# Top-k threshold search on the Vector engine: unrolled bit search with a precomputed bit table and a running candidate

A Trainium2 kernel in raw Bass, reviewed for correctness before it was run.

## The reference

~~~python
import math
import jax, jax.numpy as jnp
from jax import lax
import numpy as np
D_MODEL = 1024
BATCH = 1
SEQ = 1024
DEPTH = 2
DEC_BATCH = 1
DEC_SEQ = 64
PAST_LEN = 1024
CHUNK = 64
D_MIX = D_MODEL
A_WIDTH = D_MIX // 2
A_BLOCKS = 8
A_BLOCK_W = A_WIDTH // A_BLOCKS
CONV_W = 4
LRU_C = 8.0
B_HEAD_DIM = 64
B_WIDTH = D_MIX // 4
B_HEADS = B_WIDTH // B_HEAD_DIM
IDX_HEADS = 8
IDX_DIM = 32
TOPK_MAX = 256
C_HALF = 32
C_HEAD_DIM = 2 * C_HALF
C_WIDTH = D_MIX // 4
C_HEADS = C_WIDTH // C_HEAD_DIM
Q_BLOCK = 128
EPS = 1e-6
IN_SIZES = (A_WIDTH, A_WIDTH, B_WIDTH, B_WIDTH, B_WIDTH, B_WIDTH, IDX_HEADS * IDX_DIM, IDX_DIM, IDX_HEADS,
            C_WIDTH, C_WIDTH, C_WIDTH, C_WIDTH)
D_IN = sum(IN_SIZES)
kernel_name = 'hybrid_rglru_dsa_diffattn_stream_step'
def rmsnorm(x, g):
    xf = x.astype(jnp.float32)
    y = xf * lax.rsqrt(jnp.mean(xf * xf, axis=-1, keepdims=True) + EPS)
    return (y * g.astype(jnp.float32)).astype(x.dtype)
def causal_conv(xb, buf, w, b):
    L = xb.shape[1]
    xp = jnp.concatenate([buf, xb], axis=1)
    out = b
    for j in range(CONV_W):
        out = out + xp[:, j:j + L] * w[j]
    return out, xp[:, L:]
def rg_lru(x, h0, rw, rb, iw, ib, lam):
    B, L, _ = x.shape
    xb = x.reshape(B, L, A_BLOCKS, A_BLOCK_W)
    r = jax.nn.sigmoid((jnp.einsum('blnd,nde->blne', xb, rw).reshape(B, L, A_WIDTH) + rb).astype(jnp.float32))
    i = jax.nn.sigmoid((jnp.einsum('blnd,nde->blne', xb, iw).reshape(B, L, A_WIDTH) + ib).astype(jnp.float32))
    log_a = -LRU_C * r * jax.nn.softplus(-lam.astype(jnp.float32))
    a = jnp.exp(log_a)
    mult = jnp.sqrt(-jnp.expm1(2.0 * log_a))
    u = mult * (i * x.astype(jnp.float32))
    u = u.at[:, 0].add(a[:, 0] * h0.astype(jnp.float32))
    def combine(c1, c2):
        a1, b1 = c1
        a2, b2 = c2
        return a1 * a2, a2 * b1 + b2
    _, h = lax.associative_scan(combine, (a, u), axis=1)
    return h.astype(x.dtype), h[:, -1].astype(x.dtype)
def sweep_query_blocks(block_fn, q_arrays):
    Lq = q_arrays[0].shape[1]
    qb = Q_BLOCK if Lq % Q_BLOCK == 0 else Lq
    nb = Lq // qb
    def to_blocks(a):
        return jnp.moveaxis(a.reshape(a.shape[0], nb, qb, *a.shape[2:]), 1, 0)
    starts = jnp.arange(nb, dtype=jnp.int32) * qb
    out = lax.map(lambda args: block_fn(*args), (starts, *[to_blocks(a) for a in q_arrays]))
    out = jnp.moveaxis(out, 0, 1)
    return out.reshape(out.shape[0], Lq, *out.shape[3:])
def chunk_mask(start, qb, past_len, Lk):
    qpos = past_len + start + jnp.arange(qb, dtype=jnp.int32)
    kpos = jnp.arange(Lk, dtype=jnp.int32)
    return (kpos[None, :] // CHUNK) <= (qpos[:, None] // CHUNK)
def dsa_block(start, q, qi, w, k, v, kidx, past_len, topk):
    qb, Lk = q.shape[1], k.shape[1]
    mask = chunk_mask(start, qb, past_len, Lk)
    s_idx = jax.nn.relu(jnp.einsum('bqhd,bkd->bqhk', qi, kidx) * (IDX_DIM ** -0.5))
    score = jnp.einsum('bqhk,bqh->bqk', s_idx, w).astype(jnp.float32) * (IDX_HEADS ** -0.5)
    score = jnp.where(mask[None], score, -jnp.inf)
    top_val, top_idx = lax.top_k(score, topk)
    valid = jnp.isfinite(top_val)
    k_sel = jax.vmap(lambda kb, ib: kb[ib])(k, top_idx)
    v_sel = jax.vmap(lambda vb, ib: vb[ib])(v, top_idx)
    s = jnp.einsum('bqhd,bqkhd->bqhk', q, k_sel).astype(jnp.float32) * (B_HEAD_DIM ** -0.5)
    s = jnp.where(valid[:, :, None, :], s, -jnp.inf)
    p = jax.nn.softmax(s, axis=-1).astype(v.dtype)
    return jnp.einsum('bqhk,bqkhd->bqhd', p, v_sel)
def diff_block(start, q, k, v, past_len, lam, lam_init, subln):
    qb, Lk = q.shape[1], k.shape[1]
    mask = chunk_mask(start, qb, past_len, Lk)
    s = jnp.einsum('bqhid,bkhid->bhiqk', q, k).astype(jnp.float32) * (C_HALF ** -0.5)
    s = jnp.where(mask, s, -jnp.inf)
    p = jax.nn.softmax(s, axis=-1)
    attn = (p[:, :, 0] - lam * p[:, :, 1]).astype(v.dtype)
    o = jnp.einsum('bhqk,bkhe->bqhe', attn, v)
    return rmsnorm(o, subln) * (1.0 - lam_init)
def layer(x, p, conv_buf, h0, past, lam_init):
    B, L, _ = x.shape
    past_bk, past_bv, past_bki, past_ck, past_cv = past
    past_len = past_bk.shape[1]
    xn = rmsnorm(x, p['norm_pre'])
    proj = jnp.einsum('bld,de->ble', xn, p['w_in'])
    offs = np.cumsum(IN_SIZES)[:-1].tolist()
    (a_x, a_g, b_q, b_k, b_v, b_g, b_iq, b_ik, b_iw, c_q, c_k, c_v, c_g) = jnp.split(proj, offs, axis=-1)
    a_c, new_buf = causal_conv(a_x, conv_buf, p['a_conv_w'], p['a_conv_b'])
    a_h, h_last = rg_lru(a_c, h0, p['a_rg_w'], p['a_rg_b'], p['a_in_w'], p['a_in_b'], p['a_lambda'])
    y_a = a_h * jax.nn.silu(a_g)
    bq = b_q.reshape(B, L, B_HEADS, B_HEAD_DIM)
    bk = b_k.reshape(B, L, B_HEADS, B_HEAD_DIM)
    bv = b_v.reshape(B, L, B_HEADS, B_HEAD_DIM)
    biq = b_iq.reshape(B, L, IDX_HEADS, IDX_DIM)
    bk_all = jnp.concatenate([past_bk, bk], axis=1)
    bv_all = jnp.concatenate([past_bv, bv], axis=1)
    bki_all = jnp.concatenate([past_bki, b_ik], axis=1)
    topk = min(TOPK_MAX, bk_all.shape[1] // 4)
    y_b = sweep_query_blocks(
        lambda s, q, qi, w: dsa_block(s, q, qi, w, bk_all, bv_all, bki_all, past_len, topk),
        (bq, biq, b_iw))
    y_b = y_b.reshape(B, L, B_WIDTH) * jax.nn.silu(b_g)
    cq = c_q.reshape(B, L, C_HEADS, 2, C_HALF)
    ck = c_k.reshape(B, L, C_HEADS, C_HEAD_DIM)
    cv = c_v.reshape(B, L, C_HEADS, C_HEAD_DIM)
    Lk = past_len + L
    ck_all = jnp.concatenate([past_ck, ck], axis=1).reshape(B, Lk, C_HEADS, 2, C_HALF)
    cv_all = jnp.concatenate([past_cv, cv], axis=1)
    f32 = jnp.float32
    lam = (jnp.exp(jnp.sum(p['c_lam_q1'].astype(f32) * p['c_lam_k1'].astype(f32)))
           - jnp.exp(jnp.sum(p['c_lam_q2'].astype(f32) * p['c_lam_k2'].astype(f32))) + lam_init)
    y_c = sweep_query_blocks(
        lambda s, q: diff_block(s, q, ck_all, cv_all, past_len, lam, lam_init, p['c_subln']),
        (cq,))
    y_c = y_c.reshape(B, L, C_WIDTH) * jax.nn.silu(c_g)
    mix = jnp.einsum('ble,ed->bld', jnp.concatenate([y_a, y_b, y_c], axis=-1), p['w_out'])
    x = x + rmsnorm(mix, p['norm_post'])
    return x, (new_buf, h_last, bk, bv, b_ik, ck, cv)
def setup_inputs(seed: int = 0) -> dict:
    key = jax.random.key(seed)
    ks = jax.random.split(key, 32)
    nrm = jax.random.normal
    u = jax.random.uniform(ks[19], (DEPTH, A_WIDTH), minval=0.9, maxval=0.999)
    a0 = u ** (1.0 / LRU_C)
    return {
        'x_prompt': nrm(ks[0], (BATCH, SEQ, D_MODEL), jnp.float32),
        'x_sample': nrm(ks[1], (DEC_BATCH, DEC_SEQ, D_MODEL), jnp.float32),
        'cache_a_conv': nrm(ks[2], (DEPTH, DEC_BATCH, CONV_W - 1, A_WIDTH), jnp.float32),
        'state_a_h': 0.5 * nrm(ks[3], (DEPTH, DEC_BATCH, A_WIDTH), jnp.float32),
        'cache_b_k': nrm(ks[4], (DEPTH, DEC_BATCH, PAST_LEN, B_HEADS, B_HEAD_DIM), jnp.float32),
        'cache_b_v': nrm(ks[5], (DEPTH, DEC_BATCH, PAST_LEN, B_HEADS, B_HEAD_DIM), jnp.float32),
        'cache_b_kidx': nrm(ks[6], (DEPTH, DEC_BATCH, PAST_LEN, IDX_DIM), jnp.float32),
        'cache_c_k': nrm(ks[7], (DEPTH, DEC_BATCH, PAST_LEN, C_HEADS, C_HEAD_DIM), jnp.float32),
        'cache_c_v': nrm(ks[8], (DEPTH, DEC_BATCH, PAST_LEN, C_HEADS, C_HEAD_DIM), jnp.float32),
        'norm_pre': 1.0 + 0.05 * nrm(ks[9], (DEPTH, D_MODEL), jnp.float32),
        'norm_post': 1.0 + 0.05 * nrm(ks[10], (DEPTH, D_MODEL), jnp.float32),
        'w_in': nrm(ks[11], (DEPTH, D_MODEL, D_IN), jnp.float32) * D_MODEL ** -0.5,
        'w_out': nrm(ks[12], (DEPTH, D_MIX, D_MODEL), jnp.float32) * D_MIX ** -0.5,
        'a_conv_w': nrm(ks[13], (DEPTH, CONV_W, A_WIDTH), jnp.float32) * CONV_W ** -0.5,
        'a_conv_b': 0.01 * nrm(ks[14], (DEPTH, A_WIDTH), jnp.float32),
        'a_rg_w': nrm(ks[15], (DEPTH, A_BLOCKS, A_BLOCK_W, A_BLOCK_W), jnp.float32) * A_BLOCK_W ** -0.5,
        'a_rg_b': 0.01 * nrm(ks[16], (DEPTH, A_WIDTH), jnp.float32),
        'a_in_w': nrm(ks[17], (DEPTH, A_BLOCKS, A_BLOCK_W, A_BLOCK_W), jnp.float32) * A_BLOCK_W ** -0.5,
        'a_in_b': 0.01 * nrm(ks[18], (DEPTH, A_WIDTH), jnp.float32),
        'a_lambda': jnp.log(a0) - jnp.log1p(-a0),
        'c_lam_q1': 0.1 * nrm(ks[20], (DEPTH, C_HALF), jnp.float32),
        'c_lam_k1': 0.1 * nrm(ks[21], (DEPTH, C_HALF), jnp.float32),
        'c_lam_q2': 0.1 * nrm(ks[22], (DEPTH, C_HALF), jnp.float32),
        'c_lam_k2': 0.1 * nrm(ks[23], (DEPTH, C_HALF), jnp.float32),
        'c_subln': 1.0 + 0.05 * nrm(ks[24], (DEPTH, C_HEAD_DIM), jnp.float32),
    }
def reference(x_prompt, x_sample, cache_a_conv, state_a_h, cache_b_k, cache_b_v, cache_b_kidx, cache_c_k, cache_c_v,
              norm_pre, norm_post, w_in, w_out, a_conv_w, a_conv_b, a_rg_w, a_rg_b, a_in_w, a_in_b, a_lambda,
              c_lam_q1, c_lam_k1, c_lam_q2, c_lam_k2, c_subln):
    Bp = x_prompt.shape[0]
    dt = x_prompt.dtype
    empty_past = (jnp.zeros((Bp, 0, B_HEADS, B_HEAD_DIM), dt), jnp.zeros((Bp, 0, B_HEADS, B_HEAD_DIM), dt),
                  jnp.zeros((Bp, 0, IDX_DIM), dt),
                  jnp.zeros((Bp, 0, C_HEADS, C_HEAD_DIM), dt), jnp.zeros((Bp, 0, C_HEADS, C_HEAD_DIM), dt))
    zero_buf = jnp.zeros((Bp, CONV_W - 1, A_WIDTH), dt)
    zero_h = jnp.zeros((Bp, A_WIDTH), dt)
    xp, xs = x_prompt, x_sample
    p_st, s_st = [], []
    for l in range(DEPTH):
        p = {'norm_pre': norm_pre[l], 'norm_post': norm_post[l], 'w_in': w_in[l], 'w_out': w_out[l],
             'a_conv_w': a_conv_w[l], 'a_conv_b': a_conv_b[l], 'a_rg_w': a_rg_w[l], 'a_rg_b': a_rg_b[l],
             'a_in_w': a_in_w[l], 'a_in_b': a_in_b[l], 'a_lambda': a_lambda[l],
             'c_lam_q1': c_lam_q1[l], 'c_lam_k1': c_lam_k1[l], 'c_lam_q2': c_lam_q2[l], 'c_lam_k2': c_lam_k2[l],
             'c_subln': c_subln[l]}
        lam_init = 0.8 - 0.6 * math.exp(-0.3 * l)
        xp, st_p = layer(xp, p, zero_buf, zero_h, empty_past, lam_init)
        xs, st_s = layer(xs, p, cache_a_conv[l], state_a_h[l],
                         (cache_b_k[l], cache_b_v[l], cache_b_kidx[l], cache_c_k[l], cache_c_v[l]), lam_init)
        p_st.append(st_p)
        s_st.append(st_s)
    def stk(states, j):
        return jnp.stack([s[j] for s in states], axis=0)
    return (xp, xs,
            stk(p_st, 0), stk(p_st, 1), stk(p_st, 2), stk(p_st, 3), stk(p_st, 4), stk(p_st, 5), stk(p_st, 6),
            stk(s_st, 0), stk(s_st, 1), stk(s_st, 2), stk(s_st, 3), stk(s_st, 4), stk(s_st, 5), stk(s_st, 6))
_drawn_inputs = setup_inputs
def setup_inputs(seed=0):
    import zlib
    import numpy as np
    out = dict(_drawn_inputs(seed))
    spreads = {}
    factors = {'a_rg_b': 22.824,
     'a_in_b': 8.0,
     'c_lam_q2': 5.686,
     'c_lam_k2': 4.76,
     'c_lam_q1': 3.532,
     'c_lam_k1': 5.679}
    for name, (base, spread) in spreads.items():
        noise = np.random.default_rng([zlib.crc32(name.encode()), seed]).standard_normal(out[name].shape)
        drawn = base * np.exp(spread * noise) if base else spread * noise
        out[name] = __import__('jax').numpy.asarray(drawn.astype(out[name].dtype))
    for name, factor in factors.items():
        out[name] = (out[name] * factor).astype(out[name].dtype)
    return out
~~~

## The kernel before

This version passed the check below.

Parts that the change does not touch are left out, as marked.

~~~python
import concourse.bass as bass
from concourse import mybir
from contextlib import ExitStack
DEPTH = 2
P = 128
DM = 1024
KT = DM // P
NPR, NSA = 1024, 64
N = NPR + NSA
NT = 9
SAMPLE = NT - 1
PAST = 1024
AW = 512
AJ = AW // P
TAPS = 4
AXW = (TAPS - 1) + NPR + (TAPS - 1) + NSA
ACW = AXW - (TAPS - 1)
AS0 = NPR + TAPS - 1
HB, DB = 4, 64
HC, DC = 4, 64
CHALF = 32
HI, DI = 8, 32
TOPK = 256
EPS = 1e-6
LRU_C = 8.0
BW = 256
UW = 256
BANK = 512
LOWEST = -3.4028234663852886e38
MASKED = -1e30
UNITS = ["iq", "ik", "ax0", "ax1", "ck", "cq", "ag0", "ag1", "bk", "bq", "bv", "bg", "cv", "cg"]
RING = 2
C_CONVW, C_CONVB, C_RB, C_IB, C_LAM, C_BUF, C_H0 = 0, 16, 20, 24, 28, 32, 44
C_GPRE, C_INIT, C_LAMV, C_SUB = 48, 56, 58, 58 + 4 * CHALF
C_N = C_SUB + DC
# ... lines 36 to 44 left out
TOKENS = [(0, 384), (384, 384), (768, 320)]
FBANKS = 4
GATE = [(0, 364), (364, 364), (728, 363)]
TMG = [(0, 2), (2, 4), (4, 6), (6, 8), (8, 9)]
GATES_AT = [3, 5, 7, 9]
ROOT_AT = 14
SCORED = [t for t in range(NT) if width(t) > TOPK]
# ... lines 52 to 55 left out
SCW = _at
IXW = SCW // 2 + N
ORDER = [2, SAMPLE, 3, 0, 1, 4, 5, 6, 7]
BITS = 31
SPLITS = [6, 2, BITS - 8]
FIRST_PROJ = 3
BACKLOG = 4
YTR = 2
def schedule():
    units = [(t, kind, h) for t in ORDER for kind in "CB" for h in range(4)]
    steps = []
    per = 8
    waiting = []
    finish = []
# ... lines 70 to 77 left out
    for i, (t, kind, h) in enumerate(units):
# ... lines 79 to 81 left out
        fill = []
        if i >= per * (ORDER.index(SAMPLE) + 1) + FIRST_PROJ and (kind == "C" or len(waiting) > BACKLOG):
            fill = some_proj()
        steps += nxt[:1]
# ... lines 86 to 95 left out
        steps += groups[1:]
        if i % per == YTR and i >= per:
            steps.append(("ytr", i // per - 1))
            waiting += [(i // per - 1, q) for q in range(4)]
    steps.append(("pv", len(units) - 1))
    steps += [("rows", n) for n in finish]
# ... lines 102 to 154 left out
ATT, STEPS = schedule()
FRONT = front()
MAPS = [s for s in STEPS if s[0] == "qk"]
SLOT = {k: n for n, k in enumerate(MAPS)}
RINGJOB = {k: n for n, k in enumerate([("fm",) + s[1:4] if s[0] == "mm" else s for s in FRONT
                                       if s[0] in ("ga", "tm") or (s[0] == "mm" and s[4] == 0)])}
XJOB = {k: n for n, k in enumerate([s for s in FRONT if s[0] in ("xt", "iw", "iqs", "ix", "ixr")])}
UNIT_END = {u: ("fm", u, 1, 2) for u in UNITS[:10]} | {u: ("tm", u, len(TMG) - 1) for u in UNITS[10:]}
UNIT_END["ik"] = ("fm", "ik", 0, 2)
TJOB = {k: n for n, k in enumerate([s for s in STEPS if s[0] in ("tr", "ytr")])}
def groups_of(i):
    return -(-(-(-width(ATT[i][0]) // P)) // 4)
def build(nc, x0, w_in, acst, gate_w, npost, w_out, ckT, kidxT, vcache,
          y, o_k, o_ik, o_v, o_conv, o_h):
    f32, bf16, i32, u16 = mybir.dt.float32, mybir.dt.bfloat16, mybir.dt.int32, mybir.dt.uint16
    ALU = mybir.AluOpType
    ACT = mybir.ActivationFunctionType
    X = mybir.AxisListType.X
    ctx = ExitStack()
    with ctx:
        f32r = mybir.dt.float32r
        room = [nc.sbuf_base]
        def region(name, cols):
            at = (room[0] + 31) // 32 * 32
            room[0] = at + 4 * cols
            return nc.alloc_sbuf_tensor_at(name, [P, cols], f32, offset=at), at
        def rounded(name, cols, at):
            return nc.alloc_sbuf_tensor_at(name, [P, cols], f32r, offset=at)
        def sb(name, cols, dt=f32):
            at = (room[0] + 31) // 32 * 32
            room[0] = at + cols * (2 if dt == bf16 else 4)
            return nc.alloc_sbuf_tensor_at(name, [P, cols], dt, offset=at)
        r_xn, at_xn = region("r_xn", KT * N)
        r_qk, at_qk = region("r_qk", 8 * N)
        r_vg, at_vg = region("r_vg", NT * DM)
        r_ax, at_ax = region("r_ax", AJ * AXW)
        r_ag, at_ag = region("r_ag", AJ * N)
        r_ix, at_ix = region("r_ix", IXW)
        r_sc, at_sc = region("r_sc", SCW)
        r_w, at_w = region("r_w", RING * KT * UW)
        r_res, at_res = region("r_res", DM)
        gpost = sb("gpost", DM)
        xres = sb("xres", DM)
        cst = sb("cst", C_N)
        ident = sb("ident", P)
        diagm = sb("diagm", P, bf16)
        chunk = sb("chunk", P, bf16)
        mhalf = sb("mhalf", HC)
        selh = rounded("selh", P, (room[0] + 31) // 32 * 32)
        sell = rounded("sell", P, (room[0] + 31) // 32 * 32 + 4 * P)
        room[0] = (room[0] + 31) // 32 * 32 + 8 * P
        sm = sb("sm", 256)
        smi = sb("smi", 32, i32)
        xnT = r_xn[:, :].rearrange("p (k n) -> p k n", k=KT)
        kTc = r_xn[:, 0:4 * PAST].rearrange("p (c n) -> p c n", c=4)
        vc = r_xn[:, 4 * PAST:8 * PAST].rearrange("p (k n) -> p k n", k=8)
        wo = r_xn[:, 0:KT * DM].rearrange("p (k n) -> p k n", k=KT)
        qk = r_qk[:, :].rearrange("p (c n) -> p c n", c=8)
        QK0 = {"ck": 0, "cq": 2, "bk": 4, "bq": 6}
        vg = r_vg[:, :].rearrange("p (t n) -> p t n", t=NT)
        VG0 = {"bv": 0, "bg": 1, "cv": 2, "cg": 3}
        xt = [r_vg[:, t * DM:(t + 1) * DM] for t in range(NT)]
        xsq = r_qk[:, 4 * N:4 * N + DM]
        rl = [r_vg[:, b * N:(b + 1) * N] for b in range(2)]
        ac = [r_vg[:, j * ACW:(j + 1) * ACW] for j in range(AJ)]
        tw = [r_vg[:, (AJ + j) * ACW:(AJ + j + 1) * ACW] for j in range(AJ)]
        tall = r_vg[:, AJ * ACW:2 * AJ * ACW]
        ax = [r_ax[:, j * AXW:(j + 1) * AXW] for j in range(AJ)]
        yTb = r_ax[:, 0:4 * N].rearrange("p (c n) -> p c n", c=4)
        ag = r_ag[:, :].rearrange("p (j n) -> p j n", j=AJ)
        iks = rounded("iks", N, at_ix)
        ikcs = rounded("ikcs", PAST, at_ix + 4 * N)
        ikf = r_ix[:, N + PAST:2 * N + PAST]
        ikc = r_sc[:, SCW - PAST:SCW]
        iwT = r_sc[0:HI, SCW - PAST - N:SCW - PAST]
        iqs = [rounded("iqs%d" % b, HI * P, at_vg + 4 * (2 * N + b * HI * P)) for b in range(2)]
        iqp = [rounded("iq_" + b, 2 * N, at_qk + 4 * n * 2 * N) for n, b in enumerate(("hi", "lo"))]
        iq3 = [a[:, :].rearrange("p (c n) -> p c n", c=2) for a in iqp]
        iqs4 = [a[:, :].rearrange("p (g c n) -> p g c n", g=4, c=2) for a in iqs]
        qpc = r_ix[:, SCW // 2:SCW // 2 + 8 * P].rearrange("p (h m c n) -> p h m c n", h=2, m=2, c=2)
        qpb = r_sc[:, 4 * N:4 * N + 4 * P].rearrange("p (h c n) -> p h c n", h=2, c=2)
        ixh = r_ix[:, :].bitcast(bf16)
        unsel = {t: ixh[:, SC0[t]:SC0[t] + width(t)] for t in SCORED}
        eqs = ixh[:, SCW:SCW + N]
        eqn = r_ix[:, :].bitcast(u16)[:, SCW + N:SCW + 2 * N]
        sc = {t: r_sc[:, SC0[t]:SC0[t] + width(t)] for t in SCORED}
        ex = [r_sc[:, b * N:(b + 1) * N] for b in range(4)]
        ring = [r_w[:, b * KT * UW:(b + 1) * KT * UW].rearrange("p (k n) -> p k n", k=KT) for b in range(RING)]
        pT = [r_w[:, b * NT * P:(b + 1) * NT * P].rearrange("p (k n) -> p k n", k=NT) for b in range(2)]
        yt = [r_w[:, 2 * NT * P + b * 512:2 * NT * P + (b + 1) * 512] for b in range(2)]
        ysq = r_w[:, 2 * NT * P + 1024:2 * NT * P + 1024 + DC]
        mixsq = r_w[:, :].bitcast(bf16)[:, 2 * (2 * NT * P + 1024 + DC):2 * (2 * NT * P + 1024 + DC) + DM]
        mixsq2 = mixsq.rearrange("p (s b) -> p s b", s=2)
        wg = r_res[:, :].rearrange("p (j g n) -> p j g n", j=AJ, g=2)
        res = r_res
        res2, gpost2 = (a[:, :].rearrange("p (s b) -> p s b", s=2) for a in (r_res, gpost))
        ssx, rsx = sm[:, 0:NT], sm[:, 16:16 + NT]
        iw = sm[:, 32:32 + NT * HI].rearrange("p (t h) -> p t h", t=NT)
        cnt, need = sm[:, 104:111], sm[:, 112:119]
        bitf = sm[:, 120:121]
        sp4, nsp8 = sm[:, 124:128], sm[:, 220:224]
        spt = sm[:, 128:144].rearrange("p (a j) -> p a j", a=4)
        lams = sm[:, 144:148]
        nlam = sm[:, 148:149]
        negm = sm[:, 152:156]
        den = sm[:, 156:160]
        rden = sm[:, 160:164]
        mixc = sm[:, 164:166]
        msc, rsc = sm[:, 168:172], sm[:, 172:176]
        sso, rso = sm[:, 176:178], sm[:, 178:180]
        hl = sm[:, 184:192].rearrange("p (j g) -> p j g", j=AJ)
        cvl = sm[:, 192:216].rearrange("p (j g c) -> p j g c", j=AJ, g=2)
        lamp = sm[:, 216:217]
        v, smask, cb, kb = smi[:, 0:7], smi[:, 7:14], smi[:, 14:21], smi[:, 21:28]
        bitv = smi[:, 28:29]
        lamjunk = sb("lamjunk", CHALF)
        sub2 = sb("sub2", DC)
        ps = ctx.enter_context(nc.psum_tensor("ps", [P, 8 * BANK], f32))
        slot_ap = [ps[:, 0:3 * BANK], ps[:, 3 * BANK:6 * BANK]]
        tbank = ps[:, 6 * BANK:7 * BANK]
        obank = ps[:, 7 * BANK:7 * BANK + DC]
        mixb = ps[:, 2 * BANK:4 * BANK].rearrange("p (s b) -> p s b", s=2)
        SEMS = []
        def sem(name):
            s = ctx.enter_context(nc.semaphore(name))
            SEMS.append(s)
            return s
        ring_filled = [sem("ring_filled%d" % b) for b in range(FBANKS)]
        ring_drained = [sem("ring_drained%d" % b) for b in range(FBANKS)]
        x_filled = [sem("x_filled0"), sem("x_filled1")]
        x_drained = [sem("x_drained0"), sem("x_drained1")]
        filled = [sem("filled_a"), sem("filled_b")]
        drained = [sem("drained_a"), sem("drained_b")]
        t_filled, t_drained = sem("t_filled"), sem("t_drained")
        o_filled, o_drained = sem("o_filled"), sem("o_drained")
        mix_filled, mix_drained = sem("mix_filled"), sem("mix_drained")
        x_in = [sem("x_in%d" % t) for t in range(NT)]
        cst_in, wg_zero, wg_in = sem("cst_in"), sem("wg_zero"), sem("wg_in")
        w_ready = [sem("w_ready0"), sem("w_ready1")]
        ikc_in = sem("ikc_in")
        ss_ready, rs_ready, xs_ready = sem("ss_ready"), sem("rs_ready"), sem("xs_ready")
        rl_used = sem("rl_used")
        pads = sem("pads")
        conv_done, cvl_done = sem("conv_done"), sem("cvl_done")
        sp_e, sp_ready = sem("sp_e"), sem("sp_ready")
        dve_step, pool_step = sem("dve_step"), sem("pool_step")
        tanh_ready, ez_ready, ez1_ready = sem("tanh_ready"), sem("ez_ready"), sem("ez1_ready")
        ikf_ready, high_ready, kc_high, kc_low = sem("ikf_ready"), sem("high_ready"), sem("kc_high"), sem("kc_low")
        kn_low = sem("kn_low")
        qc_ready, qb_ready, qp_zero = sem("qc_ready"), sem("qb_ready"), sem("qp_zero")
        decay_done, gx_done = sem("decay_done"), sem("gx_done")
        m2_ready, root_ready = sem("m2_ready"), sem("root_ready")
        u_ready, h_ready, ya_ready = sem("u_ready"), sem("h_ready"), sem("ya_ready")
        hl_ready = sem("hl_ready")
        sel_ready = sem("sel_ready")
        lam_s, lam_e, lam_ready = sem("lam_s"), sem("lam_e"), sem("lam_ready")
        negm_ready, comb_ready = sem("negm_ready"), sem("comb_ready")
        yh_ready, y_ready = sem("yh_ready"), sem("y_ready")
        yT_ready = sem("yT_ready")
        sso_ready, rso_ready, res_ready = sem("sso_ready"), sem("rso_ready"), sem("res_ready")
        xres_in = sem("xres_in")
        kc_in, wo_in, gpost_in = sem("kc_in"), sem("wo_in"), sem("gpost_in")
        stored, y_stored, ik_stored = sem("stored"), sem("y_stored"), sem("ik_stored")
        setup = ctx.enter_context(nc.semaphore("setup"))
        with nc.Block() as block:
            @block.vector
            def _(dve):
                dve.wait_ge(setup, 4)
                idr = r_xn[:, 0:P]
                nc.vector.tensor_copy(idr, ident[:, :]).then_inc(setup, 1)
                dve.wait_ge(setup, 5)
                fold = r_xn[:, P:P + DI]
                nc.vector.tensor_tensor(fold, idr[:, 0:DI], idr[:, DI:2 * DI], ALU.add).then_inc(setup, 1)
                dve.wait_ge(setup, 6)
                nc.vector.tensor_tensor(fold, fold, idr[:, 2 * DI:3 * DI], ALU.add).then_inc(setup, 1)
                dve.wait_ge(setup, 7)
                nc.vector.tensor_tensor(fold, fold, idr[:, 3 * DI:4 * DI], ALU.add).then_inc(setup, 1)
                dve.wait_ge(setup, 8)
                for n, m in enumerate((selh, sell)):
                    nc.vector.memset(m[:, :].bitcast(f32), 0.0).then_inc(setup, 1)
                    dve.wait_ge(setup, 9 + 3 * n)
                    for g in (n, n + 2):
                        nc.vector.tensor_copy(m[:, DI * g:DI * (g + 1)], fold).then_inc(setup, 1)
            @block.gpsimd
            def _(pool):
                nc.gpsimd.memset(ident[:, :], 0.0).then_inc(setup, 1)
                nc.gpsimd.memset(diagm[:, :], 0.0).then_inc(setup, 1)
                nc.gpsimd.memset(mhalf[:, :], -0.5)
                nc.gpsimd.memset(chunk[:, :], 0.0).then_inc(setup, 1)
                pool.wait_ge(setup, 3)
                nc.gpsimd.memset(chunk[0:64, 64:128], 1.0)
                nc.gpsimd.affine_select(out=ident[:, :], in_=ident[:, :], compare_op=ALU.not_equal, fill=1.0,
                                        base=0, pattern=[[-1, P]], channel_multiplier=1).then_inc(setup, 1)
                nc.gpsimd.affine_select(out=diagm[:, :], in_=diagm[:, :], compare_op=ALU.not_equal, fill=MASKED,
                                        base=0, pattern=[[-1, P]], channel_multiplier=1)
        def on_slot(key, w=3 * BANK, r=P):
            slot = slot_ap[SLOT[key] % 2][0:r, :]
            if ATT[key[1]][0] != SAMPLE and SLOT[key] % 2:
                slot = slot[:, BANK:]
            return slot[:, 0:min(w, slot.shape[1])]
        def wait_filled(eng, key):
            n = SLOT[key]
            eng.wait_ge(filled[n % 2], n // 2 + 1)
        def wait_drained(eng, key):
            n = SLOT[key]
            eng.wait_ge(drained[n % 2], n // 2 + 1)
        def drains(ins, key):
            return ins.then_inc(drained[SLOT[key] % 2], 1)
        def on_ring(key, w=BANK, r=P):
            b = RINGJOB[key] % FBANKS
            return ps[0:r, BANK * b:BANK * b + w]
        def wait_ring_filled(eng, key):
            n = RINGJOB[key]
            eng.wait_ge(ring_filled[n % FBANKS], n // FBANKS + 1)
        def wait_ring_drained(eng, key):
            n = RINGJOB[key]
            eng.wait_ge(ring_drained[n % FBANKS], n // FBANKS + 1)
        def drains_ring(ins, key):
            return ins.then_inc(ring_drained[RINGJOB[key] % FBANKS], 1)
        def wait_unit(eng, u, s):
            for p in range(len(TOKENS)):
                wait_ring_drained(eng, ("fm", u, s, p))
        def on_x(key, w=2 * BANK, r=P):
            b = FBANKS + 2 * (XJOB[key] % 2)
            return ps[0:r, BANK * b:BANK * b + w]
        def wait_x_filled(eng, key):
            n = XJOB[key]
            eng.wait_ge(x_filled[n % 2], n // 2 + 1)
        def wait_x_drained(eng, key):
            n = XJOB[key]
            eng.wait_ge(x_drained[n % 2], n // 2 + 1)
        def drains_x(ins, key):
            return ins.then_inc(x_drained[XJOB[key] % 2], 1)
        def tokens_ready(eng):
            for key in list(RINGJOB)[-FBANKS:]:
                wait_ring_drained(eng, key)
        def sample_v(kt, kind, h):
            col = {"B": 0, "C": 2}[kind] * BW + DB * h
            if kt < PAST // P:
                return vc[:, kt, (0 if kind == "B" else BW) + DB * h:(0 if kind == "B" else BW) + DB * (h + 1)], P
            return vg[0:NSA, SAMPLE, col:col + DB], NSA
        def evac_pT(eng, copy, i, g):
            t = ATT[i][0]
            r, w = rows(t), width(t)
            eng.wait_ge(t_filled, TJOB[("tr", i, g)] + 1)
            if i >= 2 and g == 0:
                eng.wait_ge(o_filled, i - 1)
            k0, k1 = 4 * g, min(4 * g + 4, w // P)
# ... lines 403 to 409 left out
        def combine(dve, link, i, f):
            t, kind, h = ATT[i]
            r, w = rows(t), width(t)
            vec = nc.vector
            maps = 2 if kind == "C" else 1
            for m in range(maps):
# ... lines 416 to 427 left out
        def divide(dve, i, link):
            t, kind, h = ATT[i]
            n, r = i // 8, rows(t)
            vec = nc.vector
            dve.wait_ge(o_filled, i + 1)
            if n >= 2 and kind == "C" and h == 0:
# ... lines 434 to 444 left out
        for layer in range(DEPTH):
            x_from = y if layer else x0
            with nc.Block() as block:
                @block.sync
                def _(sp):
# ... lines 450 to 480 left out
                    sp.wait_ge(cvl_done, AJ)
                    sp.dma_start(o_conv[layer], sm[:, 192:216]).then_inc(stored, 16)
                    sp.wait_ge(hl_ready, 1)
                    sp.dma_start(o_h[layer], sm[:, 184:192]).then_inc(stored, 16)
                    wait_unit(sp, "bk", 0)
                    wait_unit(sp, "bk", 1)
# ... lines 487 to 636 left out
                def _(act):
# ... lines 638 to 678 left out
                    def weights_out():
                        key = ("iw",)
                        wait_x_filled(act, key)
                        nc.scalar.activation(sm[:, 32:32 + SAMPLE * HI], on_x(key, SAMPLE * HI), ACT.Copy)
                        drains_x(nc.scalar.activation(sm[0:NSA, 32 + SAMPLE * HI:32 + NT * HI],
                                                      on_x(key, NT * HI)[0:NSA, SAMPLE * HI:NT * HI], ACT.Copy), key)
                    def stack_out(t, half):
# ... lines 686 to 763 left out
                    for s in STEPS:
# ... lines 765 to 787 left out
                        elif s[0] == "square":
# ... lines 789 to 795 left out
                            nc.scalar.activation(mixsq2[0:r, :, :], mixb[0:r, :, :], ACT.Square,
                                                 accum_out=sso[0:r, n % 2:n % 2 + 1]).then_inc(sso_ready, 1)
                @block.vector
                def _(dve):
                    steps = [0]
                    def link(ins):
                        steps[0] += 1
                        ins.then_inc(dve_step, 1)
                        dve.wait_ge(dve_step, steps[0])
                    vec = nc.vector
                    dve.wait_ge(cst_in, 16)
                    for q in range(2):
# ... lines 808 to 845 left out
                    vec.tensor_scalar(sp4, acc, LRU_C / 2, None, ALU.mult).then_inc(sp_ready, 1)
                    half = slice(64, P)
                    dve.wait_ge(ikc_in, 64)
                    vec.tensor_copy(ikcs[:, :], ikc).then_inc(kc_high, 1)
                    dve.wait_ge(kc_high, 1)
                    vec.tensor_tensor(ikcs[half, :], ikc[half, :], ikcs[half, :].bitcast(f32), ALU.subtract)\
                       .then_inc(kc_low, 1)
                    third = slice(64, 96)
                    n = 0
                    for key in list(RINGJOB)[:3 * len(TOKENS)]:
                        _, u, c, p = key
                        c0, cn = TOKENS[p]
                        n += 1
                        dve.wait_ge(high_ready, n)
                        src = on_ring(key, cn)
                        if u == "iq":
                            drains_ring(vec.tensor_tensor(iq3[1][:, c, c0:c0 + cn], src,
                                                          iq3[0][:, c, c0:c0 + cn].bitcast(f32), ALU.subtract), key)
                        else:
                            drains_ring(vec.tensor_tensor(iks[third, c0:c0 + cn], src[third, :],
                                                          iks[third, c0:c0 + cn].bitcast(f32), ALU.subtract), key)
                            wait_ring_drained(dve, key)
                            vec.tensor_copy(iks[96:P, c0:c0 + cn], iks[third, c0:c0 + cn].bitcast(f32))\
                               .then_inc(kn_low, 1)
                    for j in range(AJ):
                        vec.memset(ax[j][:, 0:3], 0.0)
                        ins = vec.tensor_copy(ax[j][:, 3 + NPR:6 + NPR], cst[:, C_BUF + 3 * j:C_BUF + 3 * j + 3])
                    ins.then_inc(pads, 1)
                    vec.memset(cnt, 0.0)
                    vec.memset(den, 1.0)
                    wait_x_drained(dve, ("iw",))
                    n = 0
                    for t in SCORED:
                        r, w = rows(t), min(width(t), PAST)
                        for h in range(HI):
                            wait_x_drained(dve, ("ix", t, h))
                            src = rl[n % 2][0:r, 0:w]
                            if h == 0:
                                ins = vec.tensor_scalar(sc[t][0:r, 0:w], src, iw[0:r, t, 0:1], None, ALU.mult)
                            else:
                                dve.wait_ge(rl_used, n)
                                ins = vec.scalar_tensor_tensor(sc[t][0:r, 0:w], src, iw[0:r, t, h:h + 1],
                                                               sc[t][0:r, 0:w], ALU.mult, ALU.add)
                            ins.then_inc(rl_used, 1)
                            n += 1
                    wait_x_drained(dve, ("ixr",))
                    new = sc[SAMPLE][0:NSA, PAST:PAST + NSA]
                    for h in range(HI):
                        src = rl[n % 2][0:NSA, NSA * h:NSA * (h + 1)]
                        if h == 0:
                            ins = vec.tensor_scalar(new, src, iw[0:NSA, SAMPLE, 0:1], None, ALU.mult)
                        else:
                            ins = vec.scalar_tensor_tensor(new, src, iw[0:NSA, SAMPLE, h:h + 1], new, ALU.mult, ALU.add)
                        if h < HI - 1:
                            link(ins)
                    ins.then_inc(rl_used, 1)
                    n += 1
                    dve.wait_ge(rl_used, n)
                    dve.wait_ge(pads, 1)
                    for j in range(AJ):
                        wait_unit(dve, "ax%d" % (j // 2), j % 2)
                        wcol = [cst[:, C_CONVW + AJ * k + j:C_CONVW + AJ * k + j + 1] for k in range(TAPS)]
                        link(vec.tensor_scalar(ac[j], ax[j][:, 0:ACW], wcol[0], cst[:, C_CONVB + j:C_CONVB + j + 1],
                                               ALU.mult, ALU.add))
                        for k in range(1, TAPS):
                            ins = vec.scalar_tensor_tensor(ac[j], ax[j][:, k:k + ACW], wcol[k], ac[j], ALU.mult, ALU.add)
                            if k < TAPS - 1:
                                link(ins)
                        ins.then_inc(conv_done, 1)
                    for t in SCORED:
                        if t != SAMPLE:
                            vec.memset(sc[t][0:64, width(t) - 64:width(t)], LOWEST)
                    def count(bound, last_inc):
                        for c, t in enumerate(SCORED):
                            b = bound if isinstance(bound, float) else bound[0:rows(t), c:c + 1]
                            ins = vec.tensor_scalar(unsel[t][0:rows(t), :], sc[t][0:rows(t), :], b, None,
                                                    ALU.is_ge, ALU.add, accum_out=cnt[0:rows(t), c:c + 1])
                        return ins
                    dve.wait_ge(ik_stored, 16)
                    vec.memset(unsel[SAMPLE][NSA:P, :], 0.0)
                    link(vec.memset(bitf, float(2 ** 30)))
                    vec.tensor_copy(bitv, bitf)
                    vec.memset(v, 0)
                    link(count(0.0, None))
                    link(vec.tensor_scalar(smask, cnt, float(TOPK), -1.0, ALU.is_lt, ALU.mult))
                    def search(rounds):
                        base = steps[0]
                        per = 4
                        with dve.Fori(0, rounds) as i:
                            vec.scalar_tensor_tensor(cb, v, bitv, smask, ALU.bitwise_or, ALU.bitwise_xor)\
                               .then_inc(dve_step, 1)
                            dve.wait_ge(dve_step, i * per + (base + 1))
                            count(cb.bitcast(f32), None).then_inc(dve_step, 1)
                            dve.wait_ge(dve_step, i * per + (base + 2))
                            vec.tensor_scalar(kb, cnt, float(TOPK), bitf, ALU.is_ge, ALU.mult).then_inc(dve_step, 1)
                            dve.wait_ge(dve_step, i * per + (base + 3))
                            vec.tensor_tensor(v, v, kb, ALU.bitwise_or)
                            vec.tensor_scalar(bitv, bitf, 0.5, None, ALU.mult)
                            vec.tensor_scalar(bitf, bitf, 0.5, None, ALU.mult).then_inc(dve_step, 1)
                            dve.wait_ge(dve_step, i * per + (base + 4))
                        steps[0] = base + per * rounds
                    search(SPLITS[0])
                    dve.wait_ge(decay_done, AJ)
                    dve.wait_ge(gx_done, AJ)
                    for j in range(AJ):
                        q = ax[j][:, 0:ACW]
                        vec.scalar_tensor_tensor(tw[j], q, -2.0, q, ALU.add, ALU.mult).then_inc(m2_ready, 1)
                    for j in range(AJ):
                        q = ax[j][:, 0:ACW]
                        ins = vec.tensor_scalar(q, q, -1.0, 1.0, ALU.mult, ALU.add)
                    link(ins)
                    search(SPLITS[1])
                    for j in range(AJ):
                        a = ax[j][:, 0:ACW]
                        dve.wait_ge(u_ready, j + 1)
                        vec.tensor_tensor_scan(tw[j][:, 0:NPR], a[:, 0:NPR], ac[j][:, 0:NPR], 0.0, ALU.mult, ALU.add)\
                           .then_inc(h_ready, 1)
                        vec.tensor_tensor_scan(tw[j][:, AS0:ACW], a[:, AS0:ACW], ac[j][:, AS0:ACW],
                                               cst[:, C_H0 + j:C_H0 + j + 1], ALU.mult, ALU.add).then_inc(h_ready, 1)
                    dve.wait_ge(h_ready, 2 * AJ)
                    for j in range(AJ):
                        vec.tensor_copy(hl[:, j, 0:1], tw[j][:, NPR - 1:NPR])
                        ins = vec.tensor_copy(hl[:, j, 1:2], tw[j][:, ACW - 1:ACW])
                    ins.then_inc(hl_ready, 1)
                    search(SPLITS[2])
                    link(vec.tensor_tensor(cb, v, smask, ALU.bitwise_xor))
                    thr = cb.bitcast(f32)
                    for c, t in enumerate(SCORED):
                        r, w = rows(t), width(t)
                        ins = vec.tensor_scalar(unsel[t][0:r, :], sc[t][0:r, :], thr[0:r, c:c + 1], None,
                                                ALU.is_gt, ALU.add, accum_out=cnt[0:r, c:c + 1])
                    link(ins)
                    link(vec.tensor_scalar(need, cnt, -1.0, float(TOPK), ALU.mult, ALU.add))
                    for c, t in enumerate(SCORED):
                        r, w = rows(t), width(t)
                        th = thr[0:r, c:c + 1]
                        eq, rank = eqs[0:r, 0:w], eqn[0:r, 0:w]
                        if c:
                            dve.wait_ge(sel_ready, c)
                        link(vec.tensor_scalar(eq, sc[t][0:r, :], th, None, ALU.is_equal))
                        link(vec.tensor_tensor_scan(rank, eq, eq, 0.0, ALU.add, ALU.max))
                        link(vec.scalar_tensor_tensor(eq, rank, need[0:r, c:c + 1], eq, ALU.is_gt, ALU.mult))
                        vec.scalar_tensor_tensor(unsel[t][0:r, :], sc[t][0:r, :], th, eq, ALU.is_lt, ALU.max)\
                           .then_inc(sel_ready, 1)
                    dve.wait_ge(lam_ready, 1)
                    first = {i: MAPS.index(("qk", i, 0)) for i in range(len(ATT))}
                    nmap = 0
                    for s in STEPS:
                        if s[0] == "qk":
                            i, m = s[1], s[2]
                            t, kind, h = ATT[i]
                            r, w = rows(t), width(t)
                            c = nmap % 4
                            if m == 0 and i >= 1:
                                combine(dve, link, i - 1, first[i - 1])
                            wait_filled(dve, s)
                            if nmap >= 4:
                                wait_drained(dve, MAPS[nmap - 4])
                            vec.tensor_reduce(negm[0:r, c:c + 1], on_slot(s, w, r), X, ALU.max, negate=True)\
                               .then_inc(negm_ready, 1)
                            nmap += 1
                        elif s[0] == "tr":
                            i, g = s[1], s[2]
                            if g == 0 and i == len(ATT) - 1:
                                combine(dve, link, i, first[i])
                            if ATT[i][1] == "B":
                                evac_pT(dve, vec.tensor_copy, i, g)
                            if g == 0 and i >= 1:
                                divide(dve, i - 1, link)
                        elif s[0] == "pv" and s[1] == len(ATT) - 1:
                            divide(dve, s[1], link)
                        elif s[0] == "rows":
                            n = s[1]
                            r = rows(ORDER[n])
                            dve.wait_ge(rso_ready, n + 1)
                            if n == 0:
                                dve.wait_ge(gpost_in, 16)
                            else:
                                dve.wait_ge(y_stored, 16 * n)
                            vec.scalar_tensor_tensor(res2[0:r, :, :], mixb[0:r, :, :],
                                                            rso[0:r, n % 2:n % 2 + 1], gpost2[0:r, :, :],
                                                     ALU.mult, ALU.mult).then_inc(mix_drained, 1)
                @block.tensor
                def _(pe):
                    def wait_free(key):
                        n = SLOT[key]
                        if n >= 2:
                            pe.wait_ge(drained[n % 2], n // 2)
                    def fills(ins, key):
                        ins.then_inc(filled[SLOT[key] % 2], 1)
                    def wait_ring_free(key):
                        n = RINGJOB[key]
                        if n >= FBANKS:
                            pe.wait_ge(ring_drained[n % FBANKS], n // FBANKS)
                    def fills_ring(ins, key):
                        ins.then_inc(ring_filled[RINGJOB[key] % FBANKS], 1)
                    def wait_x_free(key):
                        n = XJOB[key]
                        if n >= 2:
                            pe.wait_ge(x_drained[n % 2], n // 2)
                    def fills_x(ins, key):
                        ins.then_inc(x_filled[XJOB[key] % 2], 1)
                    def transpose_x(t):
                        r = rows(t)
                        key = ("xt", t)
                        wait_x_free(key)
# ... lines 1052 to 1267 left out
def kernel(x_prompt, x_sample, cache_a_conv, state_a_h, cache_b_k, cache_b_v, cache_b_kidx, cache_c_k, cache_c_v,
           norm_pre, norm_post, w_in, w_out, a_conv_w, a_conv_b, a_rg_w, a_rg_b, a_in_w, a_in_b, a_lambda,
           c_lam_q1, c_lam_k1, c_lam_q2, c_lam_k2, c_subln):
    import math
    import numpy as np
    import concourse.bacc as bacc
    from concourse.bass_utils import run_bass_kernel_spmd
    L = DEPTH
# ... lines 1276 to 1326 left out
    args = [nc.dram_tensor(n, a.shape, mybir.dt.float32, kind="ExternalInput").ap() for n, a in arrays.items()]
    args += [nc.dram_tensor(n, s, mybir.dt.float32, kind="ExternalOutput").ap() for n, s in outs.items()]
# ... lines 1329 to 1343 left out
~~~

## The change

The binary search for the 256th-largest index score is made shorter per bit. A table `bits` with one int32 power of two per column is built once in the setup block, which replaces the halved pair `bitf`/`bitv`. The hardware loop becomes a Python loop that keeps only the candidate `cb`: after each count, one XOR clears the bit that failed and raises the next one. Each bit then costs three dependent steps instead of four, and the final `cb` is the threshold itself.

~~~diff
--- before.py
+++ after.py
@@ -250,9 +250,8 @@
         res2, gpost2 = (a[:, :].rearrange("p (s b) -> p s b", s=2) for a in (r_res, gpost))
         ssx, rsx = sm[:, 0:NT], sm[:, 16:16 + NT]
         iw = sm[:, 32:32 + NT * HI].rearrange("p (t h) -> p t h", t=NT)
         cnt, need = sm[:, 104:111], sm[:, 112:119]
-        bitf = sm[:, 120:121]
         sp4, nsp8 = sm[:, 124:128], sm[:, 220:224]
         spt = sm[:, 128:144].rearrange("p (a j) -> p a j", a=4)
         lams = sm[:, 144:148]
         nlam = sm[:, 148:149]
@@ -265,9 +264,9 @@
         hl = sm[:, 184:192].rearrange("p (j g) -> p j g", j=AJ)
         cvl = sm[:, 192:216].rearrange("p (j g c) -> p j g c", j=AJ, g=2)
         lamp = sm[:, 216:217]
         v, smask, cb, kb = smi[:, 0:7], smi[:, 7:14], smi[:, 14:21], smi[:, 21:28]
-        bitv = smi[:, 28:29]
+        bits = sb("bits", 32, i32)
         lamjunk = sb("lamjunk", CHALF)
         sub2 = sb("sub2", DC)
         ps = ctx.enter_context(nc.psum_tensor("ps", [P, 8 * BANK], f32))
         slot_ap = [ps[:, 0:3 * BANK], ps[:, 3 * BANK:6 * BANK]]
@@ -315,11 +314,17 @@
         xres_in = sem("xres_in")
         kc_in, wo_in, gpost_in = sem("kc_in"), sem("wo_in"), sem("gpost_in")
         stored, y_stored, ik_stored = sem("stored"), sem("y_stored"), sem("ik_stored")
         setup = ctx.enter_context(nc.semaphore("setup"))
+        bits_made = ctx.enter_context(nc.semaphore("bits_made"))
         with nc.Block() as block:
             @block.vector
             def _(dve):
+                for b in range(BITS):
+                    ins = nc.vector.memset(sm[:, 224 + b:225 + b], float(2 ** (BITS - 1 - b)))
+                ins.then_inc(bits_made, 1)
+                dve.wait_ge(bits_made, 1)
+                nc.vector.tensor_copy(bits[:, 0:BITS], sm[:, 224:224 + BITS]).then_inc(bits_made, 1)
                 dve.wait_ge(setup, 4)
                 idr = r_xn[:, 0:P]
                 nc.vector.tensor_copy(idr, ident[:, :]).then_inc(setup, 1)
                 dve.wait_ge(setup, 5)
@@ -922,30 +927,24 @@
                                                     ALU.is_ge, ALU.add, accum_out=cnt[0:rows(t), c:c + 1])
                         return ins
                     dve.wait_ge(ik_stored, 16)
                     vec.memset(unsel[SAMPLE][NSA:P, :], 0.0)
-                    link(vec.memset(bitf, float(2 ** 30)))
-                    vec.tensor_copy(bitv, bitf)
+                    dve.wait_ge(bits_made, 2)
                     vec.memset(v, 0)
                     link(count(0.0, None))
                     link(vec.tensor_scalar(smask, cnt, float(TOPK), -1.0, ALU.is_lt, ALU.mult))
-                    def search(rounds):
-                        base = steps[0]
-                        per = 4
-                        with dve.Fori(0, rounds) as i:
-                            vec.scalar_tensor_tensor(cb, v, bitv, smask, ALU.bitwise_or, ALU.bitwise_xor)\
-                               .then_inc(dve_step, 1)
-                            dve.wait_ge(dve_step, i * per + (base + 1))
-                            count(cb.bitcast(f32), None).then_inc(dve_step, 1)
-                            dve.wait_ge(dve_step, i * per + (base + 2))
-                            vec.tensor_scalar(kb, cnt, float(TOPK), bitf, ALU.is_ge, ALU.mult).then_inc(dve_step, 1)
-                            dve.wait_ge(dve_step, i * per + (base + 3))
-                            vec.tensor_tensor(v, v, kb, ALU.bitwise_or)
-                            vec.tensor_scalar(bitv, bitf, 0.5, None, ALU.mult)
-                            vec.tensor_scalar(bitf, bitf, 0.5, None, ALU.mult).then_inc(dve_step, 1)
-                            dve.wait_ge(dve_step, i * per + (base + 4))
-                        steps[0] = base + per * rounds
-                    search(SPLITS[0])
+                    link(vec.scalar_tensor_tensor(cb, v, bits[:, 0:1], smask, ALU.bitwise_or, ALU.bitwise_xor))
+                    def search(first, rounds):
+                        for b in range(first, first + rounds):
+                            link(count(cb.bitcast(f32), None))
+                            link(vec.tensor_scalar(kb, cnt, float(TOPK), float(2 ** (BITS - 1 - b)),
+                                                   ALU.is_lt, ALU.mult))
+                            if b + 1 < BITS:
+                                link(vec.scalar_tensor_tensor(cb, kb, bits[:, b + 1:b + 2], cb,
+                                                              ALU.bitwise_or, ALU.bitwise_xor))
+                            else:
+                                link(vec.tensor_tensor(cb, cb, kb, ALU.bitwise_xor))
+                    search(0, SPLITS[0])
                     dve.wait_ge(decay_done, AJ)
                     dve.wait_ge(gx_done, AJ)
                     for j in range(AJ):
                         q = ax[j][:, 0:ACW]
@@ -953,9 +952,9 @@
                     for j in range(AJ):
                         q = ax[j][:, 0:ACW]
                         ins = vec.tensor_scalar(q, q, -1.0, 1.0, ALU.mult, ALU.add)
                     link(ins)
-                    search(SPLITS[1])
+                    search(SPLITS[0], SPLITS[1])
                     for j in range(AJ):
                         a = ax[j][:, 0:ACW]
                         dve.wait_ge(u_ready, j + 1)
                         vec.tensor_tensor_scan(tw[j][:, 0:NPR], a[:, 0:NPR], ac[j][:, 0:NPR], 0.0, ALU.mult, ALU.add)\
@@ -966,10 +965,9 @@
                     for j in range(AJ):
                         vec.tensor_copy(hl[:, j, 0:1], tw[j][:, NPR - 1:NPR])
                         ins = vec.tensor_copy(hl[:, j, 1:2], tw[j][:, ACW - 1:ACW])
                     ins.then_inc(hl_ready, 1)
-                    search(SPLITS[2])
-                    link(vec.tensor_tensor(cb, v, smask, ALU.bitwise_xor))
+                    search(SPLITS[0] + SPLITS[1], SPLITS[2])
                     thr = cb.bitcast(f32)
                     for c, t in enumerate(SCORED):
                         r, w = rows(t), width(t)
                         ins = vec.tensor_scalar(unsel[t][0:r, :], sc[t][0:r, :], thr[0:r, c:c + 1], None,
~~~

## The check

The check is the build for the chip, then a run in the instruction-level simulator with its race detector on. The run must end, and the outputs must be finite and agree with the reference within bounds. The ways it can end:

A. it passes
B. a data race: two accesses to the same memory (SBUF, PSUM or DRAM) that nothing orders, a PSUM bank conflict among them
C. a semaphore race: a wait that different increments can meet, or an increment or clear that is not ordered with a wait and can change what the wait sees
D. deadlock or hang: instructions wait on each other for ever, whether the build finds the cycle, the simulator stops, or the run times out
E. NaN or inf turns up in an output or on the way
F. wrong values: finite, but they differ from the reference by more than the check allows
G. a read of memory that was never written or still holds another tile's data, or an access out of bounds
H. the build refuses the kernel: no space, an operand or instruction that the hardware rules do not allow, or a check of the builder such as low-precision accumulation
I. the chip stops the program with an error

## The review, before the run

**Search algebra (safe).** The old candidate was `(v | bit) ^ smask`. The new update is `cb ^ (kb | bits[b+1])`, where `kb` is bit b exactly when `cnt < TOPK`. XOR with `smask` commutes, and bits b and b+1 are distinct, so the candidates match the old ones trip for trip, negative branch included. At b = 30 the `tensor_tensor` XOR only clears a failed bit, which leaves the old `v ^ smask`.

**Indices (safe).** `SPLITS` is [6, 2, 23], so the calls cover b = 0–5, 6–7 and 8–30. The highest table column read is 30, and the copy writes columns 0 to 30. Staging uses `sm` columns 224–254 of 256, above `nsp8` at 220–223.

**Dtypes (safe).** Powers of two up to 2^30 are exact in fp32 and in the int32 conversion. The int32 pointer scalar has the form `bitv` had. `smask` already used two immediates with int32 output.

**Space (safe).** The visible tensors total about 210,944 bytes per partition before and 211,072 after. The Trainium skill's SBUF page gives about 208 KiB usable, which is 212,992 bytes.

**`bits_made` (safe).** The last of 31 memsets increments it to 1, a wait follows, and the copy raises it to 2. Like `setup`, it is created outside `sem()`, so it is not in `SEMS`. The wait for 2 should hold in both layers.

**Inside the search (safe).** Every count, `kb` and `cb` write passes through `link`. The count reads `cb` only after it is complete, and `cb` is rewritten two links later. `steps` advances by 3 × 31 = 93 in program order. `v` is zeroed before `link(count(0.0, None))` and read after it. Rows 64–127 of the sample column keep `cnt` = 0 and finish at all ones as before, and they are never used as a threshold.

**Entry to the search (least trusted).** Just before it, six instructions mask the score tiles: `vec.memset(sc[t][0:64, width(t) - 64:width(t)], LOWEST)`. None of them increments a semaphore. In the old code `link(vec.memset(bitf, float(2 ** 30)))` came next. Its wait on `dve_step` also covered all earlier Vector work, so the masks had landed before `count(0.0, None)` read `sc`. That link has been deleted along with `bitf`.

What remains between the masks and the first count:
- `dve.wait_ge(ik_stored, 16)` waits for a store; the masks signal nothing that could feed it.
- `vec.memset(unsel[SAMPLE][NSA:P, :], 0.0)` and `vec.memset(v, 0)` carry no increment or wait.
- `dve.wait_ge(bits_made, 2)` was satisfied in the setup block, so it orders nothing issued in this layer.

The first semaphore wait that covers the masks is therefore the one inside `link(count(0.0, None))`, after the count has read them. For t = 2 to 7 the count reads all of `sc[t][0:rows(t), :]`, including the 64 × 64 corner just written. This is a read after write on one engine with no semaphore.

The Trainium skill's VectorE page says the pipeline drain does not make such a read safe. It also records that one intervening Vector operation removed the stale read on silicon. Two memsets lie between here, so values may well come out right. A detector working from semaphore order would still report the pair. Elsewhere the shown Vector code guards such reads explicitly: `pads`, `rl_used`, `h_ready`, `kc_high`, and the waits on `setup` around `fold`.

The neighbouring `unsel[SAMPLE]` memset covers partitions 64–127 while the count writes 0–63, so that pair is disjoint. Earlier score accumulation is closed by `dve.wait_ge(rl_used, n)`.

The remaining doubt is whether the detector treats Vector program order as completion order. The density of same-engine waits suggests it does not.

Chances: A 20%, B 71%, C 2%, D 1%, E 1%, F 2%, G 1%, H 2%, I 0%.

Forecast: B.

## The result

The version failed with a data race.

~~~text
RaceCondition: Single-core race (core 0)
READ(r_sc_55) without proper synchronization with prior op WRITE(r_sc_55) which is DVE instruction #189, but this READ is only synchronized with DVE instructions through #187.
Prior Instruction I-2064 : DVE Memset out=[dt.float32@r_sc_55_set+320:[[5312, 64], [1, 64]]] mode=Const constant=4286578687 
Current Instruction I-2074 : DVE TensorScalarPtr out=[dt.bfloat16@r_ix_54_set:[[7488, 128], [1, 384]], dt.float32@sm_67_set+104:[[256, 128], [1, 1]]] in=[dt.float32@r_sc_55_set:[[5312, 128], [1, 384]], 0] op0=AluOpType.is_ge reverse0=False op1=AluOpType.add reverse1=False apply_transpose=False is_tensor_scalar_addr=False is_scalar_tensor_tensor=False is_tensor_tensor_scan=False negate_second_output=False 
~~~

## The repair

A later version passed the same check. Against the failing version:

~~~diff
--- before.py
+++ after.py
@@ -923,19 +923,19 @@
                     def count(bound, last_inc):
                         for c, t in enumerate(SCORED):
                             b = bound if isinstance(bound, float) else bound[0:rows(t), c:c + 1]
                             ins = vec.tensor_scalar(unsel[t][0:rows(t), :], sc[t][0:rows(t), :], b, None,
                                                     ALU.is_ge, ALU.add, accum_out=cnt[0:rows(t), c:c + 1])
                         return ins
                     dve.wait_ge(ik_stored, 16)
                     vec.memset(unsel[SAMPLE][NSA:P, :], 0.0)
                     dve.wait_ge(bits_made, 2)
-                    vec.memset(v, 0)
+                    link(vec.memset(v, 0))
                     link(count(0.0, None))
                     link(vec.tensor_scalar(smask, cnt, float(TOPK), -1.0, ALU.is_lt, ALU.mult))
                     link(vec.scalar_tensor_tensor(cb, v, bits[:, 0:1], smask, ALU.bitwise_or, ALU.bitwise_xor))
                     def search(first, rounds):
                         for b in range(first, first + rounds):
                             link(count(cb.bitcast(f32), None))
                             link(vec.tensor_scalar(kb, cnt, float(TOPK), float(2 ** (BITS - 1 - b)),
                                                    ALU.is_lt, ALU.mult))
                             if b + 1 < BITS:
~~~

## Why

**The two instructions.** The prior one is a memset at `r_sc_55_set+320`, 64 partitions by 64 columns, with constant 4286578687. That constant is 0xFF7FFFFF, the bits of `LOWEST`. Tile t = 2 has width 384, so `sc[t][0:64, width(t) - 64:width(t)]` covers columns 320 to 383: this is the mask of t = 2.

The current instruction reads `r_sc` from column 0, 128 partitions by 384 columns, with the immediate 0 and `is_ge`/`add`. Its accumulator goes to `sm` column 104, the first column of `cnt`. It is the c = 0 instruction of `count(0.0, None)`, and its columns include the mask's.

**What lies between.** The instruction names run from I-2064 to I-2074. Counted with the waits, the listing gives the same distance:
- six masks, t = 2 to 7 (2064–2069)
- `dve.wait_ge(ik_stored, 16)` (2070)
- the `unsel[SAMPLE]` memset (2071)
- `dve.wait_ge(bits_made, 2)` (2072)
- `vec.memset(v, 0)` (2073)
- the first count (2074)

None of the masks or the two memsets raises a semaphore. The `ik_stored` wait is for a store. The setup block had already met the `bits_made` wait.

**The numbers #187 and #189.** The last linked Vector instruction before the masks is the k = 2 step of the convolution for j = 3. The k = 3 step raises `conv_done`, but the Vector engine does not wait on it there. The t = 2 mask follows. That fits #187 as the last ordered instruction, #188 as the k = 3 step and #189 as the mask.

**Why the earlier version passed.** It had `link(vec.memset(bitf, float(2 ** 30)))` after the masks. `link` attaches an increment of `dve_step` and waits for it, and the detector counts all earlier Vector instructions as ordered by such a wait. That link stood on `bitf` but also ordered the masks. Replacing `bitf` by the `bits` table removed the only such wait between masks and count.

**The repair.** `link(vec.memset(v, 0))` puts an increment and a wait between the masks and the count again. The wait comes after all six masks, so it orders t = 3 to 7 too, though the tool stopped at the first pair. It is a real wait on a completion increment, so it cures the missing order and does not merely hide the report. `v` itself did not need it, since `link(count(0.0, None))` already stands between that memset and the read of `v` for `cb`.

Every other line is unchanged in the passing version. The `bits` table, `bits_made`, the unrolled `search` and the XOR update are therefore not themselves at fault; what failed was the order lost with the deleted link. Putting the link on the `unsel[SAMPLE]` memset instead should serve equally well (not run).

**Not settled.** Whether the simulated values of the failing version were right is not shown, because the run stopped at the race.

## On a chip

Harm is unlikely, though no run on a chip is shown. The Trainium skill's VectorE page says the drain does not make a same-engine read after write safe, but that one intervening Vector instruction removed the stale reads it measured; here seven lie between each mask and the count of its own tile. By that page's model of held instructions, the `unsel[SAMPLE][NSA:P, :]` memset, which starts in quadrant 2 after writes starting in quadrant 0, would also wait for the masks to finish, but the page calls this a model that no vendor document describes.

## The review in hindsight

The forecast was right, in cause as well as letter. The deciding step was to ask what the deleted line ordered besides its own operand: "Its wait on `dve_step` also covered all earlier Vector work, so the masks had landed before `count(0.0, None)` read `sc`." It then closed each remaining wait in turn, `ik_stored` and `bits_made`, as ordering nothing about the masks.

The open doubt, "whether the detector treats Vector program order as completion order", is answered by the message: it does not.

One real flaw is small. "Two memsets lie between here" counts only from the last mask to the first count. The reported pair, t = 2, has five further masks and two memsets between, and every later mask likewise has seven Vector instructions between it and its own count. The change of start partition in the `unsel[SAMPLE]` memset, which bears on the chip under the same skill page, was used only to show that the ranges are disjoint.

## What to carry to other kernels

When a change deletes an instruction that carried an increment and a wait, list everything issued before it on that engine that no earlier wait there covers, whether or not it has an increment of its own, and find the next wait that covers each item before its reader. A completion wait on one Vector instruction also orders the earlier ones for the detector, so a link on an unrelated operand can be the only thing that orders a write with its read. A wait on a semaphore already met in an earlier block orders nothing issued since.
